# A change to a kernel

A Trainium2 kernel in raw Bass. Each change is traced through the code before it is run; then its result is given, and at the end why.

## The inputs

From the reference program:

~~~python
D_MODEL = 1024
BATCH = 1
SEQ = 256
DEPTH = 1
GRID_W = 64
CTX_LEN = 256
EPS = 1e-6
DN_HEADS = 4
DN_DK = 128
DN_DV = 128
DN_KEY = DN_HEADS * DN_DK
DN_VAL = DN_HEADS * DN_DV
DN_CONV = 3
CHUNK = 64
SC_WIDTH = 512
SC_CONV = 3
FN_GROUPS = 4
FN_GROUP_DIM = 128
FN_WIDTH = FN_GROUPS * FN_GROUP_DIM
N_BRANCH = 3
D_FF = ((8 * D_MODEL // 3 + 255) // 256) * 256
IN_SIZES = (2 * DN_KEY + DN_VAL, DN_VAL, 4 * DN_HEADS, 3 * SC_WIDTH, FN_WIDTH)
N_IN = 2 * DN_KEY + DN_VAL + DN_VAL + 4 * DN_HEADS + 3 * SC_WIDTH + FN_WIDTH
DEPTH_2 = 2
HEAD_DIM = 64
ROPE_BASE = 10000.0
CHUNK_2 = 128
D_RET = D_MODEL // 2
D_MLSTM = D_MODEL // 2
H_RET = D_RET // HEAD_DIM
H_MLSTM = D_MLSTM // HEAD_DIM
CONV_W = 3
AB_IN = 4 * D_RET + 4 * D_MLSTM + 4 * H_MLSTM
AB_SPLITS = tuple(int(s) for s in np.cumsum([D_RET] * 4 + [D_MLSTM] * 4))
H_ATTN = D_MODEL // HEAD_DIM
H_KV = 4
GQA_G = H_ATTN // H_KV
WINDOW = 128
BLK = 128
ATTN_IN = D_MODEL + 2 * H_KV * HEAD_DIM
def setup_inputs(seed=0):
    out = dict(first_inputs(seed))
    for name, value in second_inputs(seed + 1).items():
        if name != "x":
            out[name + "_2"] = value
    return out
def setup_inputs(seed=0):
    import zlib
    import numpy as np
    out = dict(_drawn_inputs(seed))
    spreads = {}
    factors = {'ctx': 12.032,
     'c_ctx': 20.693,
     'norm1_g': 6.198,
     'dn_a_log': 2.978,
     'dn_onorm_g': 35.307,
     'b_gate': 8.0,
     'norm2_g': 8.0,
     'final_g': 2.683,
     'norm_w_2': 5.555,
     'ret_norm_w_2': 8.0,
     'mlstm_conv_b_2': 64.0,
     'mlstm_norm_w_2': 46.26,
     'attn_q_norm_w_2': 21.458,
     'attn_k_norm_w_2': 8.0,
     'attn_sink_2': 8.0}
    for name, (base, spread) in spreads.items():
        noise = np.random.default_rng([zlib.crc32(name.encode()), seed]).standard_normal(out[name].shape)
        drawn = base * np.exp(spread * noise) if base else spread * noise
        out[name] = jnp.asarray(drawn.astype(out[name].dtype))
    for name, factor in factors.items():
        out[name] = (out[name] * factor).astype(out[name].dtype)
    return out
~~~

## The kernel

This version passes the check below. Parts that the changes do not touch are left out, as marked.

~~~python
import numpy as np
import concourse.bass as bass
import concourse.mybir as mybir
F32 = mybir.dt.float32
F32R = mybir.dt.float32r
ALU = mybir.AluOpType
ACT = mybir.ActivationFunctionType
AX = mybir.AxisListType
P = 128
D = 1024
KD = D // P
L = 256
T = 2 * L
CH = 128
NC = T // CH
# ... lines 16 to 22 left out
GROUPS = ((0, 8), (8, 8), (16, 6))
MODS = 3 * 24
MODS_FIRST = 9
# ... lines 26 to 31 stand in the diff
                  ("sconv", 12), ("onorm", 1), ("alog", 1), ("dtb", 1), ("eps", 1), ("eps64", 1), ("lgp", 8), ("lgb", 16),
                  ("mconv", 24), ("mcb", 8), ("gateb", 1), ("gatef", 1), ("retn", 4), ("mn", 4), ("qnw", 1), ("knw", 1),
                  ("sink", 16), ("poscol", 2), ("pick", 2), ("unused", 1)):
# ... lines 35 to 43 left out
CALL, NCALL = _columns((("ident", P), ("mean_d", P), ("ones", P), ("mean_128", P), ("mean_64", P), ("big_f", P),
                        ("big_b", P)))
C1, NC1 = _columns((("lev_f", (LV - 1) * 64), ("lev_b", (LV - 1) * 64), ("id64", 64), ("dft_ch", 2 * P), ("dft_tok", 4 * L)))
# ... lines 47 to 53 stand in the diff
ALL_POOL = ("z", "scc", "sx", "sb", "fn", "mg", "mv", "mo")
def make_plan():
    tile, chunks, entries, entry_of, fences = {}, [], [], {}, []
    def add(*key):
        tile[key] = len(tile)
# ... lines 59 to 97 left out
    def mod(count=1):
        for _ in range(count):
            n = mods[0]
            if n < MODS:
                chunk("mod", n)
                direct([("modrow", n)])
            if 0 < n <= MODS:
                add("modcol", n - 1)
            mods[0] += 1
# ... lines 107 to 154 left out
    for b, (gate, y) in enumerate((("g1", "ysc"), ("g2", "yfn"))):
# ... lines 156 to 158 left out
            split("w_gate", 4 * b + j, [(gate, 2 * j), (gate, 2 * j + 1)])
        for j in range(2):
# ... lines 161 to 198 stand in the diff
    add("oss", 1)
    use([("g0", 5)])
    add("osp", 0)
    add("osp", 1)
    split("w_gate", 11, [("g0", 6), ("g0", 7)])
# ... lines 204 to 264 left out
    def front(s):
        two = (2 * s, 2 * s + 1)
# ... lines 267 to 350 left out
def build(nc, dram, out):
# ... lines 352 to 355 left out
    def sb(name, shape, at=None, dt=F32):
        n = int(np.prod(shape[1:]))
        start = words[0] if at is None else at
        assert start + n <= limit, (name, start + n, limit)
        if at is None:
            words[0] += n
        return nc.alloc_sbuf_tensor_at(name, list(shape), dt, offset=base + 4 * start)
# ... lines 363 to 368 left out
    phase_at = words[0]
# ... lines 370 to 376 left out
    tiny = sb("tiny", [P, 320])
# ... lines 378 to 389 left out
    arena = words[0]
    def S(name):
        a, b = SMALL[name]
        return small[:, a:b]
# ... lines 394 to 403 left out
    qk = sb("qk", [P, 8, T], arena)
# ... lines 405 to 408 left out
    a2 = arena + 12288
# ... lines 410 to 415 left out
    fch = sb("fch", [P, 2, 4, 2, P], a2)
    fy = sb("fy", [P, 4, L], a2 + 6696)
    sgate = sb("sgate", [P, KD, L], a2 + 2600)
    rows = sb("rows", [P, 4, T], arena + 8192)
    sqr = sb("sqr", [P, 2, T], arena + 10240)
# ... lines 421 to 435 stand in the diff
    ogate = sqh[:, :, 0:L]
    zsave = sb("zsave", [P, 4, L], h_at - 4096)
# ... lines 438 to 520 left out
    def sem(name):
        if name not in named:
            named[name] = nc.alloc_semaphore(name)
        return named[name]
    def full(eng, *key):
        eng.wait_ge(psum_full, tile[key] + 1)
    def evacuated(eng, *key):
        eng.wait_ge(bank_free[tile[key] % BANKS], tile[key] // BANKS + 1)
    def bank(*key):
        return ps[:, tile[key] % BANKS, :]
    def free(ins, *key):
        ins.then_inc(bank_free[tile[key] % BANKS], 1)
# ... lines 533 to 555 left out
    def chunk_of(s):
        return (s, (1, 0, 3, 2)[s])
    def vbf(i):
        return B["vb"][:, i].rearrange("p a b -> p (a b)")
    def softplus_act(act, link, name, r, midway=None):
        act.wait_ge(sem(name + "_x"), 1)
        link(nc.scalar.activation(r[:, 1, :], r[:, 0, :], ACT.Abs))
        nc.scalar.activation(r[:, 1, :], r[:, 1, :], ACT.Exp, scale=-1.0).then_inc(sem(name + "_e"), 1)
# ... lines 564 to 568 left out
        V = nc.vector
# ... lines 570 to 579 left out
    def scan_dve(dve, src, dst, op, start, done):
        V = nc.vector
        for d in range(2):
            rr = slice(32 * d, 32 * d + 32)
            turn = 1 if d == 0 else -1
            for c in range(NC):
                tk = slice(CH * c, CH * c + CH)
# ... lines 587 to 605 left out
    def _(sp):
# ... lines 607 to 610 left out
        for n, ch in enumerate(chunks):
# ... lines 612 to 617 left out
            src = dram[ch["name"]][ch["i"]]
            sp.dma_start(raw[n % RAW][:, 0:src.shape[1]], src).then_inc(landed[n % RAW], 16)
# ... lines 620 to 632 left out
    def _(pool):
        link = linker(pool, "pool", pool_own)
        def lo(e):
            if entries[e]["by"]:
                pool.wait_ge(hi_ready, e + 1)
                nc.gpsimd.tensor_tensor(wl[e % SPLIT][:, 0:entries[e]["words"]], part(e),
                                        wh[e % SPLIT][:, 0:entries[e]["words"]].bitcast(F32),
                                        ALU.subtract).then_inc(lo_ready[1], 1)
# ... lines 641 to 716 left out
    def _(pe):
# ... lines 718 to 720 left out
        def begin(*key):
            t = tile[key]
            assert t == nexts[0], (key, t, nexts[0])
            nexts[0] += 1
            if t >= BANKS:
                pe.wait_ge(bank_free[t % BANKS], t // BANKS)
            return ps[:, t % BANKS, :]
        def close(ins):
            ins.then_inc(psum_full, 1)
# ... lines 730 to 737 left out
        def dense(key, xh, xl, nk, cols, before=None):
# ... lines 739 to 749 left out
        def by_token(what, half):
# ... lines 751 to 754 left out
            for c in range(NC):
                b = begin(what, half, c)
                tk = slice(CH * c, CH * c + CH)
# ... lines 758 to 797 left out
        def mod(count=1):
            for _ in range(count):
                mod_one()
        def square_sum(name, k, src=sqh):
# ... lines 802 to 823 left out
        def group_sums(key, w, src, groups=range(4)):
# ... lines 825 to 835 left out
        def group_spread(key, src, heads=1):
            b = begin(*key)
            for g in range(4):
                rows = (slice(0, P),) if heads == 1 else HALF
                for e, h in enumerate(rows):
                    r = 32 * g + 16 * e
                    ins = nc.tensor.matmul(b[h, P * g:P * g + P], ident[:, r:r + 1].to_broadcast([P, h.stop - h.start]),
                                           src, start=True, stop=True)
# ... lines 844 to 852 left out
        def behind(name, m, src=sqh):
# ... lines 854 to 875 left out
        def ffn(nm, norm_name, halves, early=None, after=None):
            cols = slice(T - L * halves, T)
            xh, xl = lambda k: h_hi[:, k, cols], lambda k: h_lo[:, k, cols]
            for g, (k0, nk) in enumerate(GROUPS):
# ... lines 880 to 893 left out
                for m in range(KD):
                    dense(("fo" + nm, KD * g + m), lambda k: gh[:, k, cols], lambda k: gl[:, k, cols], nk, cols,
                          (lambda k: pe.wait_ge(sem("g_split" + nm), k0 + k + 1)) if m == 0 else None)
# ... lines 897 to 934 left out
                ins = nc.tensor.matmul(b[:, 256 * t:256 * t + 256], fnT[:, g, P * t:P * t + P], K1("dft_ch"),
                                       start=True, stop=True)
# ... lines 937 to 958 left out
        for br, (gate, y, src) in enumerate((("g1", "ysc", scy), ("g2", "yfn", fy))):
# ... lines 960 to 962 left out
            for m in range(KD):
                if m % 4 == 0:
# ... lines 965 to 978 stand in the diff
                for i in hh:
                    r = 32 * d + i
# ... lines 981 to 993 stand in the diff
                    for hf, h in enumerate(HALF):
# ... lines 995 to 1001 stand in the diff
                    if lv == 1:
                        evacuated(pe, "X0T", n)
                    else:
                        evacuated(pe, "ZT", n, lv - 1)
                    b = begin("Y", n, lv)
# ... lines 1007 to 1011 left out
                for n in two:
# ... lines 1013 to 1023 left out
                    b = begin("Z", n, lv)
                    for i in hh:
                        for h in HALF:
                            ins = nc.tensor.matmul(b[h, 64 * i:64 * i + 64], Yc[h, n % 2, i, :],
                                                   Tmc[h, n % 2, i, :], start=True, stop=True)
                    close(ins)
                for n in two:
                    if lat and lv == 1:
                        tk = slice(CH * cs[n % 2], CH * cs[n % 2] + CH)
                        b = begin("KQ", n)
                        for i in hh:
# ... lines 1035 to 1040 stand in the diff
            for i in hh:
                for d, b in enumerate(bs):
                    near, far = HALF[d], HALF[1 - d]
                    ins = nc.tensor.matmul(b[near, 64 * i:64 * i + 64], B["A"][far, d, i, near],
# ... lines 1045 to 1050 stand in the diff
            bs = [begin("ZT", n, LV - 1) for n in two]
            for i in hh:
                for d, b in enumerate(bs):
                    near = HALF[d]
                    ins = nc.tensor.matmul(b[near, 64 * i:64 * i + 64], Tmc[near, d, i, :], Yc[near, d, i, :],
                                           start=True, stop=True)
# ... lines 1057 to 1102 stand in the diff
            group_sums(("oss", i), CA("mean_128")[:, 0:32], vbf(i))
        for m in range(5, KD):
            hdense(("g0", m), LAT)
# ... lines 1106 to 1128 left out
        for what, src, x in (("rswq", "rq", lq), ("rswk", "rk", lk)):
# ... lines 1130 to 1146 left out
        def scores(what, key, c):
            b = [begin(what, key, e) for e in range(2)]
            tk = slice(CH * c, CH * c + CH)
# ... lines 1150 to 1222 left out
        def rows_of(s):
            cc = chunk_of(s)
            lines = [slice(32 * d, 32 * d + 32) for d in range(2)]
            tk = [slice(CH * c, CH * c + CH) for c in cc]
# ... lines 1227 to 1388 left out
    def _(act):
        link = linker(act, "act", act_own)
        A = nc.scalar.activation
        eps = S("eps")
        modn = [0]
        def hi(e):
# ... lines 1395 to 1399 left out
            A(wh[e % SPLIT][:, 0:x["words"]], part(e), ACT.Copy).then_inc(hi_ready, 1)
        ahead = splitter(hi)
        def mod(count=1):
            for _ in range(count):
                n = modn[0]
                modn[0] += 1
                if n < MODS:
                    full(act, "modrow", n)
                    free(A(modrow[:, n % 2, :], bank("modrow", n)[:, 0:256], ACT.Copy), "modrow", n)
        def square(name, k, nm_res, dst=sqh):
# ... lines 1410 to 1420 left out
        def behind(name, m, of, nm_res, dst=sqh):
# ... lines 1422 to 1425 left out
        def shift(name, nidx, nm_res):
            lay, sec = nidx // 2, 3 * (nidx % 2)
            for k in range(KD):
                act.wait_ge(sem(name + "_mul"), k + 1)
                for r, cc in nm_res:
                    v = 0 if r is res_l else 1
                    ins = A(h_hi[:, k, cc], hraw[:, k % 4, cc], ACT.Identity,
                            bias=mods[:, lay, 8 * sec + k, v:v + 1])
                ins.then_inc(sem(name + "_hi"), 1)
        def decay(d, n):
            if d + n == 0:
                act.wait_ge(sem("ctx2_in"), 32)
            if n < 8:
                A((Wd if d == 0 else Wb)[:, 4 * (n % 2) + n // 2, :], K2("dist_f" if d == 0 else "dist_b"), ACT.Exp,
                  scale=S("lgb")[:, 8 * d + n:8 * d + n + 1])
            else:
                A(QD[:, d, n - 8, :], K2("pos_f" if d == 0 else "pos_b"), ACT.Exp,
                  scale=S("lgp")[:, 2 * (n - 8) + d:2 * (n - 8) + d + 1])
        CT, LT = (res_c, slice(0, L)), (res_l, slice(L, T))
        def final_squares(k):
            A(sqh[:, k, L:T], res_l[:, k, :], ACT.Square)
            A(sqh[:, k, 0:L], res_l[:, k, :], ACT.Square, scale=S("fing")[:, k:k + 1]).then_inc(sem("b1_sq"), 1)
        def ffn(nm, halves, early=None, after=None):
            c0 = T - L * halves
            for g, (k0, nk) in enumerate(GROUPS):
# ... lines 1451 to 1454 left out
                for j in range(k0, k0 + nk + 1):
# ... lines 1456 to 1458 left out
                    if j < k0 + nk:
                        ahead("fa" + nm, j)
                        full(act, "fa" + nm, j)
                        if j >= 4:
                            act.wait_ge(sem("g_split" + nm), j - 3)
# ... lines 1464 to 1466 left out
                    if j > k0:
                        i = j - 1
                        evacuated(act, "fb" + nm, i)
                        A(gh[:, i - k0, c0:T], sil[:, i % 4, c0:T], ACT.Copy).then_inc(sem("g_hi" + nm), 1)
# ... lines 1471 to 1483 left out
        A(S("cvec"), S("cvec"), ACT.Silu).then_inc(sem("cst_ready"), 1)
# ... lines 1485 to 1491 left out
        for m in range(13):
            if m < 12:
# ... lines 1494 to 1500 left out
                lat = bank("qkv", m)[:, 0:L] if only else bank("qkv", m)[:, L:T]
                free(A(cb[:, m % 3, L + 2:L + 2 + 4 * (GRID + 1)].rearrange("p (r w) -> p r w", r=4)[:, :, 0:GRID],
                       lat.rearrange("p (r w) -> p r w", r=4), ACT.Copy), "qkv", m)
            if m >= 1:
                i = m - 1
                dst = qk[:, i, :] if i < 8 else vT[:, i - 8, :]
# ... lines 1507 to 1516 left out
        A(rows[0:64, 0, :], bank("ba", 0)[0:64, :], ACT.Identity, bias=S("dtb")[0:64, :]).then_inc(sem("dsp_x"), 1)
# ... lines 1518 to 1522 left out
        for what in ("z", "scc", "sx", "sb", "fn"):
            for i in range(4):
                if i % 2 and what != "z":
# ... lines 1526 to 1531 left out
                    A(sqr[:, m % 2, cc], qk[:, m, cc], ACT.Square).then_inc(sem("l2_sq"), 1)
# ... lines 1533 to 1554 left out
        A(tiny[:, 64:96].rearrange("p (c x) -> p c x", c=NC)[:, :, 4:8], GT[:, :, 32:36],
          ACT.Exp).then_inc(sem("eG"), 1)
# ... lines 1557 to 1571 left out
        for gate, off, dst in (("g1", 8, gate0), ("g2", 16, sgate)):
            for m in range(8):
                ahead(gate, m)
# ... lines 1575 to 1601 stand in the diff
                    h = HALF[d] if lv == LV - 1 else slice(0, P)
                    full(act, "Y", n, lv)
                    free(A(Yc[h, d], bank("Y", n, lv)[h, 0:256].rearrange("p (h e) -> p h e", h=4), ACT.Copy),
                         "Y", n, lv)
                if lv == 2 and s % 2 == 0:
                    ahead("g0", s, depth=2)
                if lat and lv == 1:
# ... lines 1609 to 1632 stand in the diff
            A(B["vb"][:, i].rearrange("p (h a) b -> p h (a b)", h=2), oacc[:, 2 * i:2 * i + 2, :],
              ACT.Square).then_inc(sem("o_sq"), 1)
# ... lines 1635 to 1640 stand in the diff
        ahead("wo", 0, depth=2)
        mod(2)
        for k in range(KD):
            evacuated(act, "ydn", k)
            A(mgh[:, k, :], merged[:, k, :], ACT.Copy).then_inc(sem("mg_hi"), 1)
# ... lines 1646 to 1655 left out
        A(rc[:, 64:P], bank("ss", "b1")[:, 64:P], ACT.Sqrt, bias=eps).then_inc(sem("fin_eps"), 1)
# ... lines 1657 to 1660 left out
        A(rfin[:], bank("sp", "b1")[:, L:T], ACT.Copy).then_inc(sem("fin_copied"), 1)
        mod(2)
        shift("b1", 2, (CT, LT))
        for what, dst, sc in (("rq", lq, 1.0), ("rk", lk, 0.125)):
# ... lines 1665 to 1670 left out
        A(tin2[:, 0:16], tin2[:, 16:32], ACT.Exp).then_inc(sem("decays"), 1)
# ... lines 1672 to 1707 left out
        def conv_silu(m):
            dst = lq[:, m, :] if m < 4 else lk[:, m - 4, :]
            act.wait_ge(sem("mconv_sum"), m + 1)
            A(dst.rearrange("p (r w) -> p r w", r=2),
              cy2[:, m % 2, 0:2 * (L + 1)].rearrange("p (r w) -> p r w", r=2)[:, :, 0:L], ACT.Silu,
              bias=S("mcb")[:, m:m + 1]).then_inc(sem("mconv_done"), 1)
# ... lines 1714 to 1733 left out
        A(scr[0:64, 0, :], scr[0:64, 1, :], ACT.Identity, bias=S("gatef")[0:64, :]).then_inc(sem("mlf_x"), 1)
# ... lines 1735 to 1746 left out
        def front(s):
            for d in range(2 if s > 0 else 0):
                n = 2 * s + d
                end = CH - 1 if d == 0 else 0
# ... lines 1751 to 1756 left out
            for d in range(2):
# ... lines 1758 to 1762 left out
                A(tin3[:, 8 * d:8 * d + 8], tin3[:, 16 + 8 * d:24 + 8 * d], ACT.Exp).then_inc(sem("mW"), 1)
        front(0)
        act.wait_ge(sem("NS_zero"), 1)
        for s in range(NC):
# ... lines 1767 to 1779 left out
            for d, c in enumerate(chunk_of(s)):
                n = 2 * s + d
                full(act, "MN", n)
                dst = mout[:, :, CH * c:CH * c + CH] if d == 0 else mback[c][:]
# ... lines 1784 to 1794 left out
        for k in range(KD):
            if k >= 4:
                act.wait_ge(sem("mout_ready"), k - 3)
            A(rmh[:, k, :], (rout if k < 4 else mout)[:, k % 4, :], ACT.Copy).then_inc(sem("rm_hi"), 1)
# ... lines 1799 to 1836 left out
        for u in range(16 + 2):
            if u == 1:
                mod(3)
            if u < 16:
# ... lines 1841 to 1846 left out
                A(t4[:, 6:8], t4[:, 8:10], ACT.Exp).then_inc(sem("e_ready"), 1)
# ... lines 1848 to 1854 left out
            if u >= 2:
                w_ = u - 2
                evacuated(act, "ao", w_)
                A(aoh[:, w_ // 2, P * (w_ % 2):P * (w_ % 2) + P], otmp[:, w_ % 2, :],
                  ACT.Copy).then_inc(sem("ao_hi"), 1)
# ... lines 1860 to 1867 left out
    def _(dve):
        link = linker(dve, "dve", dve_own)
        V = nc.vector
        modn = [0]
        def lo(e):
            if entries[e]["by"] == 0:
                dve.wait_ge(hi_ready, e + 1)
                V.tensor_tensor(wl[e % SPLIT][:, 0:entries[e]["words"]], part(e),
                                wh[e % SPLIT][:, 0:entries[e]["words"]].bitcast(F32),
                                ALU.subtract).then_inc(lo_ready[0], 1)
        ahead = splitter(lo)
        def mod(count=1):
            for _ in range(count):
                n = modn[0]
                modn[0] += 1
                if 0 < n <= MODS:
                    n -= 1
                    full(dve, "modcol", n)
                    lay, c = n // 24, n % 24
                    o = 48 * lay + 2 * c
                    bias = S("bmod")[:, o:o + 2].unsqueeze(2).to_broadcast([P, 2, 2])
                    parts = bank("modcol", n)[:, 0:256].rearrange("p (m j r) -> p m r j", m=2, j=4)[:, :, 0:2, :]
                    link(V.tensor_reduce(mods[:, lay, 2 * c:2 * c + 2, :], parts, AX.X, ALU.add))
                    free(V.tensor_tensor(mods[:, lay, 2 * c:2 * c + 2, :], mods[:, lay, 2 * c:2 * c + 2, :], bias,
                                         ALU.add), "modcol", n)
                    if c in (7, 19):
                        evacuated(dve, "modcol", n)
                        i = 2 * lay + (c == 19)
                        sec = 1 if c == 7 else 4
                        g = S("gain")[:, 8 * i:8 * i + 8].unsqueeze(2).to_broadcast([P, KD, 2])
                        link(V.scalar_tensor_tensor(coef[:, i], mods[:, lay, 8 * sec:8 * sec + 8, :], 1.0, g,
                                                    ALU.add, ALU.mult))
# ... lines 1900 to 1933 left out
        def ffn(nm, lay, halves, early=None):
            c0 = T - L * len(halves)
            for g, (k0, nk) in enumerate(GROUPS):
# ... lines 1937 to 1939 left out
                for j in range(k0, k0 + nk + 1):
# ... lines 1941 to 1950 left out
                    if j > k0:
                        i = j - 1
                        dve.wait_ge(sem("g_hi" + nm), i + 1)
                        V.tensor_tensor(gl[:, i - k0, c0:T], sil[:, i % 4, c0:T],
                                        gh[:, i - k0, c0:T].bitcast(F32), ALU.subtract).then_inc(sem("g_split" + nm), 1)
# ... lines 1956 to 1976 left out
        for m in range(12):
# ... lines 1978 to 1982 left out
            conv(cy[:, m % 2, at:], cb[:, m % 3, at:], S("dconv")[:, 3 * m:3 * m + 3], n).then_inc(sem("conv_sum"), 1)
# ... lines 1984 to 2033 left out
            free(V.tensor_tensor(scy[:, i, :], bank("sb", i)[:, 0:L], scy[:, i, :], ALU.mult), "sb", i)
# ... lines 2035 to 2054 left out
        for m in range(KD):
            evacuated(dve, "g2", m)
            full(dve, "yfn", m)
            link(V.tensor_tensor(sgate[:, m, :], bank("yfn", m)[:, 0:L], sgate[:, m, :], ALU.mult))
            free(V.tensor_tensor(merged[:, m, :], merged[:, m, :], sgate[:, m, :], ALU.add), "yfn", m)
        full(dve, "yfn", 7)
# ... lines 2061 to 2071 stand in the diff
                big = CA("big_f" if d == 0 else "big_b")
                evacuated(dve, "GR", n)
                V.tensor_tensor(tiny[:, 168 + 4 * d:172 + 4 * d], GRb[:, d, :, end],
# ... lines 2075 to 2081 stand in the diff
                dve.wait_ge(sem("D"), n + 1)
                full(dve, "KK", n)
# ... lines 2084 to 2090 stand in the diff
                    mask = K1("lev_f" if d == 0 else "lev_b")[h, 0:64].unsqueeze(1).to_broadcast([64, 4, 64])
                    ins = V.tensor_tensor(Xc[h, d, 0], B["A"][h, d, :, h], mask, ALU.mult)
                ins.then_inc(sem("x0_ready"), 1)
                for h in HALF:
                    ins = V.tensor_copy(Ac[h, d], B["A"][h, d, :, h])
                ins.then_inc(sem("blocks"), 1)
# ... lines 2097 to 2115 stand in the diff
                n, c = 2 * s + d, cs[d]
                if lat and (lv, d) == (1, 0):
                    late_decay(1)
                if lat and lv == 2:
# ... lines 2120 to 2126 stand in the diff
                if lv == 4:
                    dve.wait_ge(sem("D"), n + 1)
                    kds = tiny[:, 176 + 4 * d:180 + 4 * d].unsqueeze(2).to_broadcast([P, 4, P])
                    ins = V.tensor_tensor(B["kd"][:, d], ktok[:, c], kds, ALU.mult)
                    if not lat:
# ... lines 2132 to 2138 stand in the diff
            for lv in range(1, LV):
                if lv == 3 and s % 2 == 0:
                    ahead("g0", s, depth=2)
                for d in range(2):
# ... lines 2143 to 2149 left out
                            ins = V.tensor_tensor(B["TT"][h, d, :, h], TTc[h, d], zt[h], ALU.subtract)
                    else:
                        near, far = HALF[d], HALF[1 - d]
                        ins = V.tensor_scalar(B["TT"][near, d, :, far], zt[near], -1.0, None, ALU.mult)
                    free(ins, "ZT", n, lv)
                    if lv < LV - 1:
                        full(dve, "Z", n, lv)
                        free(V.tensor_tensor(Tmc[:, d], Tmc[:, d],
# ... lines 2158 to 2189 stand in the diff
            V.reciprocal(B["kd"][:, i, 0, :], B["kd"][:, i, 0, :]).then_inc(sem("o_inv"), 1)
        for i in range(2):
            full(dve, "osp", i)
            o = oacc[:, 2 * i:2 * i + 2, :]
            free(V.scalar_tensor_tensor(o, o, S("onorm"), bank("osp", i).rearrange("p (h t) -> p h t", h=2),
# ... lines 2195 to 2197 left out
            ahead("g0", 6 + i, depth=1)
        ahead("wo", 0, depth=2)
# ... lines 2200 to 2206 stand in the diff
            V.tensor_tensor(mgl[:, m, :], merged[:, m, :], mgh[:, m, :].bitcast(F32),
                            ALU.subtract).then_inc(sem("mg_split"), 1)
# ... lines 2209 to 2267 left out
        for s in range(NC):
# ... lines 2269 to 2272 left out
            for what, d in jobs:
                c = cc[d]
                full(dve, what, s)
                dst = rout[:, :, CH * c:CH * c + CH]
                src = bank(what, s).rearrange("p (t e) -> p t e", t=4)
# ... lines 2278 to 2342 left out
        for s in range(NC):
            for d, c in enumerate(chunk_of(s)):
                rr = slice(32 * d, 32 * d + 32)
                tk = slice(CH * c, CH * c + CH)
                end = CH * c + (CH - 1 if d == 0 else 0)
# ... lines 2348 to 2372 left out
        def weights(s):
            for g in range(2):
                for d, c in enumerate(chunk_of(s)):
                    n = 2 * s + d
                    end = CH - 1 if d == 0 else 0
                    big = CA("big_b" if d == 0 else "big_f")
# ... lines 2379 to 2444 left out
        for k in range(KD):
# ... lines 2446 to 2448 left out
            V.tensor_tensor(rml[:, k, :], (rout if k < 4 else mout)[:, k % 4, :], rmh[:, k, :].bitcast(F32),
                            ALU.subtract).then_inc(sem("rm_split"), 1)
        def project(what, lay, halves):
            for m in range(KD):
                ahead(what, m, depth=min(SPLIT, KD + 2 - m))
                full(dve, what, m)
                for r, cc in halves:
                    v = 0 if r is res_l else 1
                    src = bank(what, m)[:, cc] if len(halves) == 2 else bank(what, m)[:, 0:L]
# ... lines 2458 to 2569 left out
    for lv in range(LV - 1):
# ... lines 2571 to 2696 left out
    for nm, w1, w2 in (("0", a["w_ffn_in"][0], a["w_ffn_out"][0]), ("1", a["ffn_w_in_2"][0], a["ffn_w_out_2"][0]),
                       ("2", a["ffn_w_in_2"][1], a["ffn_w_out_2"][1])):
# ... lines 2699 to 2702 left out
def kernel(**inputs):
# ... lines 2704 to 2707 left out
    for name, a in layout({k: np.asarray(v) for k, v in inputs.items()}).items():
        a = np.ascontiguousarray(a)
        arrays["in_" + name] = a
        dram[name] = nc.dram_tensor("in_" + name, a.shape, mybir.dt.from_np(a.dtype), kind="ExternalInput").ap()
# ... lines 2712 to 2716 left out
~~~

## The check

Each version is built for the chip and then run in the instruction-level simulator with its race detector on. The run must end, and the outputs must be finite and agree with the reference within bounds. A version can fail by a data race, a semaphore race, a deadlock, NaN or inf, wrong values, a read of memory that it has not written, or a refusal by the build. The simulator fills memory that was never written with NaN and refuses most reads of bytes that still belong to an earlier tile.

## Change 1, to the kernel above

~~~diff
--- before.py
+++ after.py
@@ -26,6 +26,7 @@
 EPS = 1e-6
 BIG = 1e30
 LV = 7
+MOD_LEVELS = (1, 3, 5)
 SMALL = {}
 _n = 0
 for _name, _w in (("cvec", 32), ("bmod", 144), ("gain", 48), ("fing", 8), ("bgate", 24), ("dconv", 36),
@@ -47,7 +48,7 @@
 C2, NC2 = _columns((("rope_c", L), ("rope_s", L), ("swap", P), ("dist_f", P), ("dist_b", P),
                     ("keep_f", P), ("keep_b", P), ("pos_f", P), ("pos_b", P), ("pair", 4 * P), ("pairx", 4 * P), ("hot", 40)))
 def sprinkled(nm, j):
-    return {"1": (2, 4, 8, 10, 14, 18, 20), "2": (2,)}.get(nm, ()).count(j)
+    return {"1": (4, 10, 18), "2": (2,)}.get(nm, ()).count(j)
 RETENTION_NORM = ((), (("rss", 0),), (("rss", 1), ("rsp", 0), ("rss", 2)), (("rsp", 1), ("rss", 3), ("rsp", 2)))
 MLSTM_NORM = ((("mss", 0), ("mss", 1), ("msp", 0)),
               (("mss", 2), ("msp", 1), ("mss", 3), ("msp", 2), ("msp", 3)))
@@ -161,38 +162,49 @@
             chunk("w_scfn", 2 * b + j)
             direct([(y, 4 * j + i) for i in range(4)])
     fence()
-    for s in range(NC):
-        two = (2 * s, 2 * s + 1)
+    for s in range(NC + 1):
+        two, past = (2 * s, 2 * s + 1), (2 * s - 2, 2 * s - 1)
+        if s < NC:
+            for n in two:
+                add("GR", n)
+            for n in two:
+                add("KK", n)
+        if s == 0:
+            mod(4)
+        else:
+            for n in past:
+                add("W", n)
+            for n in past:
+                add("V", n)
+            for n in past:
+                if s > 2:
+                    add("O", n)
+        if s == NC:
+            continue
         for n in two:
-            add("GR", n)
-            add("KK", n)
-        for n in two:
-            mod(2 - n % 2)
             add("X0T", n)
-        mod()
+        for n in past:
+            if s > 0:
+                add("U", n)
         if s % 2 == 0:
             load("w_gate", 8 + s // 2, [("g0", s), ("g0", s + 1)])
-        for lv in range(1, LV):
+        for lv in range(1, LV - 1):
             for n in two:
                 add("Y", n, lv)
             for n in two:
                 add("ZT", n, lv)
-                if lv < LV - 1:
-                    add("Z", n, lv)
+                add("Z", n, lv)
             for n in two:
                 if s >= 2 and lv == 1:
                     add("KQ", n)
+            if lv in MOD_LEVELS:
+                mod()
+        for n in two:
+            add("Y", n, LV - 1)
+        mod()
+        for n in two:
+            add("ZT", n, LV - 1)
         use([("g0", s)])
-        for n in two:
-            add("W", n)
-        for n in two:
-            add("V", n)
-        for n in two:
-            if s >= 2:
-                add("O", n)
-        for n in two:
-            if s < 3:
-                add("U", n)
     split("w_gate", 10, [("g0", 4)])
     entry(KD * P, [("g0", 5)])
     add("oss", 0)
@@ -421,15 +433,16 @@
     l2c = sb("l2c", [P, 2, P], arena + 11264)
     DB = ("A", "Tm", "TT", "X", "Y", "vb", "kd")
     B = {name: sb("d_" + name, [P, 2, 4, CH], a2 + 1024 * i) for i, name in enumerate(DB)}
-    B["E"] = sb("d_E", [P, 2, 4, CH], arena + 8192)
+    E2 = (sb("d_E", [P, 2, 4, CH], arena + 8192), qk[:, 4:8, 0:L].rearrange("p i (d c) -> p d i c", d=2))
     B["aT"] = sb("d_aT", [P, 2, 4, CH], spare)
-    B["wT"] = B["A"]
-    Xc = sb("d_Xc", [P, 2, 2, 4, 64], a2 + 1024 * DB.index("X"))
+    B["wT"] = B["X"]
+    B["new"] = B["vb"]
+    Xc = sb("d_Xc", [P, 2, 2, 4, 64], phase_at + C1["dft_ch"][0])
     Tmc = sb("d_Tmc", [P, 2, 4, 64], a2 + 1024 * DB.index("Tm"))
     TTc = sb("d_TTc", [P, 2, 4, 64], a2 + 1024 * DB.index("Tm") + 512)
     Yc = sb("d_Yc", [P, 2, 4, 64], a2 + 1024 * DB.index("Y"))
     Ac = sb("d_Ac", [P, 2, 4, 64], a2 + 1024 * DB.index("Y") + 512)
-    B["qg"] = B["E"]
+    eGl = lambda s, d: tiny[:, (160, 184)[s % 2] + 4 * d:(164, 188)[s % 2] + 4 * d]
     oacc = sb("oacc", [P, 4, L], a2 + 7168)
     GRb = sb("GRb", [P, 2, 4, CH], arena + 9216)
     St = sb("St", [P, 2, 4, P], a2 + 8192)
@@ -965,14 +978,11 @@
                     w = slot("w_scfn", 2 * br + m // 4)
                 o = P * (m % 4)
                 plain((y, m), lambda k: w[:, 512 * k + o:512 * k + o + P], lambda k: src[:, k, :], 4, L)
-        for s in range(NC):
-            two = (2 * s, 2 * s + 1)
-            lat = s >= 2
+        hh = range(4)
+        def before_blocks(s):
             cs = chunk_of(s)
-            hh = range(4)
-            for n in two:
-                d, c = n % 2, cs[n % 2]
-                tk = slice(CH * c, CH * c + CH)
+            for d in range(2):
+                n, tk = 2 * s + d, slice(CH * cs[d], CH * cs[d] + CH)
                 if n == 0:
                     evacuated(pe, "gt", 0)
                 b = begin("GR", n)
@@ -981,13 +991,64 @@
                     ins = nc.tensor.matmul(b[:, P * i:P * i + P], ident[:, r:r + 1].to_broadcast([P, P]), RM[:, tk],
                                            start=True, stop=True)
                 close(ins)
+            for d in range(2):
+                n, tk = 2 * s + d, slice(CH * cs[d], CH * cs[d] + CH)
                 b = begin("KK", n)
                 for i in hh:
                     ins = nc.tensor.matmul(b[:, P * i:P * i + P], qk[:, i, tk], qk[:, i, tk],
                                            start=True, stop=True)
                 close(ins)
+        def new_values(s):
+            for n in (2 * s, 2 * s + 1):
+                pe.wait_ge(sem("kbg_ready"), n + 1)
+                evacuated(pe, "ZT", n, LV - 1)
+                b = begin("W", n)
+                for i in hh:
+                    ins = nc.tensor.matmul(b[:, P * i:P * i + P], B["X"][:, n % 2, i, :], B["TT"][:, n % 2, i, :],
+                                           start=True, stop=True)
+                close(ins)
+            for n in (2 * s, 2 * s + 1):
+                evacuated(pe, "W", n)
+                pe.wait_ge(sem("ops_ready"), n + 1)
+                if s == 0:
+                    pe.wait_ge(sem("S_zero"), 1)
+                else:
+                    evacuated(pe, "U", n - 2)
+                b = begin("V", n)
+                for i in hh:
+                    nc.tensor.matmul(b[:, P * i:P * i + P], B["TT"][:, n % 2, i, :], B["vb"][:, n % 2, i, :],
+                                     start=True, stop=False)
+                    ins = nc.tensor.matmul(b[:, P * i:P * i + P], B["wT"][:, n % 2, i, :], St[:, n % 2, i, :],
+                                           start=False, stop=True)
+                close(ins)
+            if s >= 2:
+                for n in (2 * s, 2 * s + 1):
+                    evacuated(pe, "V", n)
+                    b = begin("O", n)
+                    for i in hh:
+                        nc.tensor.matmul(b[:, P * i:P * i + P], St[:, n % 2, i, :], E2[s % 2][:, n % 2, i, :],
+                                         start=True, stop=False)
+                        ins = nc.tensor.matmul(b[:, P * i:P * i + P], B["new"][:, n % 2, i, :], B["aT"][:, n % 2, i, :],
+                                               start=False, stop=True)
+                    close(ins)
+        def state_products(s):
+            for n in (2 * s, 2 * s + 1):
+                evacuated(pe, "V", n)
+                b = begin("U", n)
+                for i in hh:
+                    ins = nc.tensor.matmul(b[:, P * i:P * i + P], B["kd"][:, n % 2, i, :], B["new"][:, n % 2, i, :],
+                                           start=True, stop=True)
+                close(ins)
+        for s in range(NC):
+            two = (2 * s, 2 * s + 1)
+            lat = s >= 2
+            cs = chunk_of(s)
+            before_blocks(s)
+            if s == 0:
+                mod(4)
+            else:
+                new_values(s - 1)
             for n in two:
-                mod(2 - n % 2)
                 pe.wait_ge(sem("x0_ready"), n + 1)
                 b = begin("X0T", n)
                 for i in hh:
@@ -995,7 +1056,8 @@
                         ins = nc.tensor.matmul(b[h, 64 * i:64 * i + 64], Xc[h, n % 2, 0, i, :],
                                                ident[h, 64 * hf:64 * hf + 64], start=True, stop=True)
                 close(ins)
-            mod()
+            if s > 0:
+                state_products(s - 1)
             for lv in range(1, LV - 1):
                 for n in two:
                     pe.wait_ge(sem("x_level"), 10 * s + 2 * (lv - 1) + n % 2 + 1)
@@ -1035,6 +1097,8 @@
                             ins = nc.tensor.matmul(b[:, P * i:P * i + P], qk[:, i, tk], qk[:, 4 + i, tk],
                                                    start=True, stop=True)
                         close(ins)
+                if lv in MOD_LEVELS:
+                    mod()
             for n in two:
                 evacuated(pe, "ZT", n, LV - 2)
             bs = [begin("Y", n, LV - 1) for n in two]
@@ -1045,6 +1109,7 @@
                                            B["TT"][far, d, i, far], start=True, stop=True)
                     if i == 3:
                         close(ins)
+            mod()
             for n in two:
                 evacuated(pe, "Y", n, LV - 1)
                 evacuated(pe, "Z", n, LV - 2)
@@ -1057,46 +1122,7 @@
                     if i == 3:
                         close(ins)
             hdense(("g0", s), LAT)
-            for n in two:
-                pe.wait_ge(sem("kbg_ready"), n + 1)
-                evacuated(pe, "ZT", n, LV - 1)
-                b = begin("W", n)
-                for i in hh:
-                    ins = nc.tensor.matmul(b[:, P * i:P * i + P], B["X"][:, n % 2, i, :], B["TT"][:, n % 2, i, :],
-                                           start=True, stop=True)
-                close(ins)
-            for n in two:
-                evacuated(pe, "W", n)
-                pe.wait_ge(sem("ops_ready"), n + 1)
-                if s == 0:
-                    pe.wait_ge(sem("S_zero"), 1)
-                else:
-                    evacuated(pe, "U", n - 2)
-                b = begin("V", n)
-                for i in hh:
-                    nc.tensor.matmul(b[:, P * i:P * i + P], B["TT"][:, n % 2, i, :], B["vb"][:, n % 2, i, :],
-                                     start=True, stop=False)
-                    ins = nc.tensor.matmul(b[:, P * i:P * i + P], B["wT"][:, n % 2, i, :], St[:, n % 2, i, :],
-                                           start=False, stop=True)
-                close(ins)
-            if lat:
-                for n in two:
-                    evacuated(pe, "V", n)
-                    b = begin("O", n)
-                    for i in hh:
-                        nc.tensor.matmul(b[:, P * i:P * i + P], St[:, n % 2, i, :], B["qg"][:, n % 2, i, :],
-                                         start=True, stop=False)
-                        ins = nc.tensor.matmul(b[:, P * i:P * i + P], B["Y"][:, n % 2, i, :], B["aT"][:, n % 2, i, :],
-                                               start=False, stop=True)
-                    close(ins)
-            if s < 3:
-                for n in two:
-                    evacuated(pe, "V", n)
-                    b = begin("U", n)
-                    for i in hh:
-                        ins = nc.tensor.matmul(b[:, P * i:P * i + P], B["kd"][:, n % 2, i, :], B["Y"][:, n % 2, i, :],
-                                               start=True, stop=True)
-                    close(ins)
+        new_values(NC - 1)
         hdense(("g0", 4), LAT)
         for i in range(2):
             pe.wait_ge(sem("o_sq"), i + 1)
@@ -1575,27 +1601,41 @@
                 full(act, gate, m)
                 free(A(dst[:, m, :], bank(gate, m)[:, 0:L], ACT.Sigmoid, bias=S("bgate")[:, off + m:off + m + 1]),
                      gate, m)
-        def open_gate(m):
+        def open_gate(m, how=ACT.Sigmoid):
             full(act, "g0", m)
-            free(A(ogate[:, m, :], bank("g0", m)[:, 0:L], ACT.Sigmoid, bias=S("bgate")[:, m:m + 1]), "g0", m)
+            free(A(ogate[:, m, :], bank("g0", m)[:, 0:L], how, bias=S("bgate")[:, m:m + 1]), "g0", m)
+        def decay_exp(s, d):
+            n = 2 * s + d
+            act.wait_ge(sem("E1"), n + 1)
+            A(tiny[:, 176 + 4 * d:180 + 4 * d], tiny[:, 168 + 4 * d:172 + 4 * d], ACT.Exp)
+            A(E2[s % 2][:, d], E2[s % 2][:, d], ACT.Exp, scale=-1.0).then_inc(sem("D"), 1)
+        def weights_out(n):
+            full(act, "W", n)
+            free(A(B["wT"][:, n % 2], bank("W", n).rearrange("p (h e) -> p h e", h=4), ACT.Copy, scale=-1.0), "W", n)
+        def values_out(n):
+            full(act, "V", n)
+            free(A(B["new"][:, n % 2], bank("V", n).rearrange("p (h e) -> p h e", h=4), ACT.Copy), "V", n)
+        evacuated(act, "yfn", 7)
         for s in range(NC):
-            cs = chunk_of(s)
             lat = s >= 2
             for d in range(2):
                 n = 2 * s + d
                 end = CH - 1 if d == 0 else 0
-                if s == 0:
-                    evacuated(act, "yfn", 7)
-                else:
-                    evacuated(act, "U", 2 * s - 1)
                 full(act, "GR", n)
                 free(A(GRb[:, d], bank("GR", n).rearrange("p (h e) -> p h e", h=4), ACT.Copy), "GR", n)
                 evacuated(act, "GR", n)
-                A(tiny[:, 160 + 4 * d:164 + 4 * d], GRb[:, d, :, end], ACT.Exp).then_inc(sem("eGl"), 1)
-                act.wait_ge(sem("E1"), n + 1)
-                A(tiny[:, 176 + 4 * d:180 + 4 * d], tiny[:, 168 + 4 * d:172 + 4 * d], ACT.Exp)
-                A(B["E"][:, d], B["E"][:, d], ACT.Exp, scale=-1.0).then_inc(sem("D"), 1)
-            mod(4)
+                if s >= 2:
+                    evacuated(act, "U", n - 4)
+                A(eGl(s, d), GRb[:, d, :, end], ACT.Exp).then_inc(sem("eGl"), 1)
+            for d in range(2):
+                decay_exp(s, d)
+                if s > 0:
+                    weights_out(2 * s - 2 + d)
+            if s == 0:
+                mod(4)
+            else:
+                for d in range(2):
+                    values_out(2 * s - 2 + d)
             for lv in range(1, LV):
                 for d in range(2):
                     n = 2 * s + d
@@ -1609,24 +1649,21 @@
                     for d in range(2):
                         n = 2 * s + d
                         act.wait_ge(sem("E2"), n - 3)
-                        A(B["E"][:, d], B["E"][:, d], ACT.Exp, scale=-1.0).then_inc(sem("DT"), 1)
+                        A(E2[s % 2][:, d], E2[s % 2][:, d], ACT.Exp, scale=-1.0).then_inc(sem("DT"), 1)
                 if lat and lv == 2:
                     for d in range(2):
                         n = 2 * s + d
                         evacuated(act, "KQ", n)
-                        A(B["E"][:, d], GRb[:, d], ACT.Exp).then_inc(sem("eGR"), 1)
-            for d in range(2):
-                n = 2 * s + d
-                full(act, "W", n)
-                free(A(B["wT"][:, d], bank("W", n).rearrange("p (h e) -> p h e", h=4), ACT.Copy, scale=-1.0),
-                     "W", n)
-            open_gate(s)
+                        A(E2[s % 2][:, d], GRb[:, d], ACT.Exp).then_inc(sem("eGR"), 1)
+                if lv in MOD_LEVELS or lv == LV - 1:
+                    mod()
+            open_gate(s, ACT.Identity)
             if s == 3:
                 ahead("g0", 4)
-            for d in range(2):
-                n = 2 * s + d
-                full(act, "V", n)
-                free(A(B["Y"][:, d], bank("V", n).rearrange("p (h e) -> p h e", h=4), ACT.Copy), "V", n)
+        for n in (6, 7):
+            weights_out(n)
+        for n in (6, 7):
+            values_out(n)
         for i in range(2):
             if i == 0:
                 evacuated(act, "O", 7)
@@ -1635,6 +1672,7 @@
         for i in range(2):
             full(act, "oss", i)
             free(A(B["kd"][:, i, 0, :], bank("oss", i)[:, 0:P], ACT.Sqrt, bias=eps), "oss", i)
+        A(ogate[:, 0:4, :], ogate[:, 0:4, :], ACT.Sigmoid)
         for m in range(4, KD):
             ahead("g0", m)
             open_gate(m)
@@ -2061,11 +2099,32 @@
         V.memset(B["TT"][:], 0.0)
         V.memset(St[:], 0.0).then_inc(sem("S_zero"), 1)
         dve.wait_ge(sem("S_zero"), 1)
+        def outputs_and_state(s):
+            if s >= 2:
+                for d in range(2):
+                    n, c = 2 * s + d, chunk_of(s)[d] - 2
+                    full(dve, "O", n)
+                    dst = oacc[:, :, CH * c:CH * c + CH]
+                    src = bank("O", n).rearrange("p (h e) -> p h e", h=4)
+                    if s == 2:
+                        free(V.tensor_copy(dst, src), "O", n)
+                    else:
+                        if d == 0:
+                            evacuated(dve, "O", 5)
+                        free(V.tensor_tensor(dst, dst, src, ALU.add), "O", n)
+            if s < 3:
+                for d in range(2):
+                    n = 2 * s + d
+                    dve.wait_ge(sem("eGl"), n + 1)
+                    full(dve, "U", n)
+                    for i in range(4):
+                        ins = V.scalar_tensor_tensor(St[:, d, i], St[:, d, i], eGl(s, d)[:, i:i + 1],
+                                                     bank("U", n)[:, P * i:P * i + P], ALU.mult, ALU.add)
+                    free(ins, "U", n)
         for s in range(NC):
             cs = chunk_of(s)
             lat = s >= 2
-            if s > 0:
-                full(dve, "U", 2 * s - 1)
+            E = E2[s % 2]
             for d in range(2):
                 n, c = 2 * s + d, cs[d]
                 end = CH - 1 if d == 0 else 0
@@ -2075,7 +2134,7 @@
                                 GT[:, c, 32 * d:32 * d + 4], ALU.subtract)
                 for i in range(4):
                     g = GT[:, c, 32 * d + i:32 * d + i + 1]
-                    ins = V.scalar_tensor_tensor(B["E"][:, d, i], GRb[:, d, i], g, big, ALU.subtract, ALU.max)
+                    ins = V.scalar_tensor_tensor(E[:, d, i], GRb[:, d, i], g, big, ALU.subtract, ALU.max)
                 ins.then_inc(sem("E1"), 1)
             for d in range(2):
                 n, c = 2 * s + d, cs[d]
@@ -2084,7 +2143,7 @@
                 for i in range(4):
                     be = GT[:, c, 64 + 4 * d + i:65 + 4 * d + i]
                     ins = V.scalar_tensor_tensor(B["A"][:, d, i], bank("KK", n)[:, P * i:P * i + P], be,
-                                                 B["E"][:, d, i], ALU.mult, ALU.mult)
+                                                 E[:, d, i], ALU.mult, ALU.mult)
                 free(ins, "KK", n)
                 evacuated(dve, "KK", n)
                 for h in HALF:
@@ -2097,19 +2156,22 @@
                 dve.wait_ge(sem("x0_ready"), n + 1)
                 idb = K1("id64").unsqueeze(1).to_broadcast([P, 4, 64])
                 V.tensor_tensor(Tmc[:, d], idb, Xc[:, d, 0], ALU.subtract).then_inc(sem("t_init"), 1)
+            if s == 0:
+                mod(4)
             for d in range(2):
                 n = 2 * s + d
                 full(dve, "X0T", n)
                 idb = K1("id64").unsqueeze(1).to_broadcast([P, 4, 64])
                 free(V.tensor_tensor(TTc[:, d], idb, bank("X0T", n)[:, 0:256].rearrange("p (h e) -> p h e", h=4),
                                      ALU.subtract), "X0T", n)
-            mod(4)
+            if s > 0:
+                outputs_and_state(s - 1)
             def late_decay(d):
                 n, c = 2 * s + d, cs[d]
                 big = CA("big_b" if d == 0 else "big_f")
                 for i in range(4):
                     g = GT[:, c, 32 * d + i:32 * d + i + 1]
-                    ins = V.scalar_tensor_tensor(B["E"][:, d, i], GRb[:, d, i], g, big, ALU.subtract, ALU.max,
+                    ins = V.scalar_tensor_tensor(E[:, d, i], GRb[:, d, i], g, big, ALU.subtract, ALU.max,
                                                  reverse0=True)
                 ins.then_inc(sem("E2"), 1)
             def beside(lv, d):
@@ -2120,7 +2182,7 @@
                     dve.wait_ge(sem("DT"), n - 3)
                     full(dve, "KQ", n)
                     free(V.tensor_tensor(B["aT"][:, d], bank("KQ", n).rearrange("p (h e) -> p h e", h=4),
-                                         B["E"][:, d], ALU.mult), "KQ", n)
+                                         E[:, d], ALU.mult), "KQ", n)
                 if lv == 3:
                     bet = GT[:, c, 64 + 4 * d:68 + 4 * d].unsqueeze(2).to_broadcast([P, 4, P])
                     V.tensor_tensor(B["vb"][:, d], vtok[:, c], bet, ALU.mult)
@@ -2132,7 +2194,7 @@
                         ins.then_inc(sem("ops_ready"), 1)
                 if lat and lv == 5:
                     dve.wait_ge(sem("eGR"), n - 3)
-                    V.tensor_tensor(B["qg"][:, d], qk[:, 4:8, CH * c:CH * c + CH], B["E"][:, d],
+                    V.tensor_tensor(E[:, d], qk[:, 4:8, CH * c:CH * c + CH], E[:, d],
                                     ALU.mult).then_inc(sem("ops_ready"), 1)
             if lat:
                 late_decay(0)
@@ -2158,32 +2220,14 @@
                                              bank("Z", n, lv)[:, 0:256].rearrange("p (h e) -> p h e", h=4),
                                              ALU.subtract), "Z", n, lv)
                     beside(lv, d)
+                if lv in MOD_LEVELS or lv == LV - 1:
+                    mod()
             for d in range(2):
                 n, c = 2 * s + d, cs[d]
                 full(dve, "Y", n, LV - 1)
                 bx = tiny[:, 96 + 8 * c + 4 * d:100 + 8 * c + 4 * d].unsqueeze(2).to_broadcast([P, 4, P])
                 V.tensor_tensor(B["X"][:, d], ktok[:, c], bx, ALU.mult).then_inc(sem("kbg_ready"), 1)
-            if lat:
-                for d in range(2):
-                    n, c = 2 * s + d, cs[d] - 2
-                    full(dve, "O", n)
-                    dst = oacc[:, :, CH * c:CH * c + CH]
-                    src = bank("O", n).rearrange("p (h e) -> p h e", h=4)
-                    if s == 2:
-                        free(V.tensor_copy(dst, src), "O", n)
-                    else:
-                        if d == 0:
-                            evacuated(dve, "O", 5)
-                        free(V.tensor_tensor(dst, dst, src, ALU.add), "O", n)
-            if s < 3:
-                for d in range(2):
-                    n = 2 * s + d
-                    dve.wait_ge(sem("eGl"), n + 1)
-                    full(dve, "U", n)
-                    for i in range(4):
-                        ins = V.scalar_tensor_tensor(St[:, d, i], St[:, d, i], tiny[:, 160 + 4 * d + i:161 + 4 * d + i],
-                                                     bank("U", n)[:, P * i:P * i + P], ALU.mult, ALU.add)
-                    free(ins, "U", n)
+        outputs_and_state(NC - 1)
         ahead("g0", 5)
         for i in range(2):
             evacuated(dve, "oss", i)
@@ -2200,7 +2244,7 @@
         mod(2)
         for m in range(KD):
             full(dve, "ydn", m)
-            evacuated(dve, "g0", m)
+            evacuated(dve, "g0", max(m, 4))
             link(V.tensor_tensor(ogate[:, m, :], bank("ydn", m)[:, 0:L], ogate[:, m, :], ALU.mult))
             free(V.tensor_tensor(merged[:, m, :], merged[:, m, :], ogate[:, m, :], ALU.add), "ydn", m)
             dve.wait_ge(sem("mg_hi"), m + 1)
~~~

### Trace

1. Hunks in order.
 - `MOD_LEVELS` and `sprinkled`: "1" goes from seven mod slots to three.
 - `make_plan`: tile order becomes a pipeline over `NC + 1` trips; W, V, O, U of step s-1 run inside step s.
 - Buffers: `E2` (second copy over `qk[:, 4:8, 0:L]`), `wT` over X, `new` over vb, `Xc` over `dft_ch`/`dft_tok`, `eGl` at `tiny` 160 and 184; keys `E` and `qg` go.
 - PE: `before_blocks`, `new_values`, `state_products`; mods move into the levels.
 - ACT: `open_gate` with Identity then a Sigmoid; `decay_exp`, `weights_out`, `values_out`; waits on U and the Y copies of V go.
 - DVE: `outputs_and_state` moved; `E` per step; mods moved; `full U` at step start goes; the gate wait becomes `max(m, 4)`.

2. Does the mod total agree? Old: 2+1+1 = 4 per step, 16, plus 7 sprinkled = 23. New: 4 at s=0, then levels 1, 3, 5 and the last, 4 per step, giving 20, plus 3 = 23. ACT and DVE use `lv in MOD_LEVELS or lv == LV - 1`, also four. Counts agree on all engines.

3. Does PE follow the plan (`assert t == nexts[0]`)? s=0: GR0 GR1 KK0 KK1, `mod(4)`, X0T0 X0T1, levels. s=1: GR2 GR3 KK2 KK3 W0 W1 V0 V1 X0T2 X0T3 U0 U1. s=3: past is 4, 5 and `s > 2` adds O4 O5 before X0T; PE has `if s >= 2` with argument 2. Trip 4: W6 W7 V6 V7 O6 O7, then `continue`; PE calls `new_values(NC - 1)`. Last level: Y, Y, mod, ZT, ZT on both. The order matches.

4. Can the eight rotating banks lock? Take s=3 with GR6 as 0: KK 2-3, W 4-5, V 6-7, O 8-9, X0T 10-11, U 12-13, Y 14-15, ZT/Z 16-19, KQ 20-21. Before it: g0 at -1, ZT -2 and -3, modcol -4, modrow -5, Y -6 and -7. W4 needs modcol (-4), which DVE frees in its last-level `mod()`. V5 (7) needs g0 2, freed by ACT in `open_gate(2)` before step 3. ZT (16) needs O4, which DVE frees after X0T and before its level loop. KQ (20) needs U4, freed there too. Nothing needs a later tile.

5. Do the engine orders cross? ACT at s does `decay_exp(s,0)`, W, `decay_exp(s,1)`, W, then V. `E1` on DVE depends only on GR, which PE issues before W. PE's V waits W evacuated, `ops_ready` and U of the prior step, all earlier. DVE posts `x0_ready` before it waits for X0T, and U comes only after ACT's V copies. At s=0 DVE posts `x0_ready` before `mod(4)`. The last-level mod on PE precedes ZT; its modcol needs the modrow that ACT copied at level 5. No cycle appears.

6. Is the g0 chunk able to block mods? It comes before the level-1 mod in the chunk order. ACT splits it at level 2 and DVE at level 3, neither behind the level-5 mod. The ring depth `RAW` is left out; with three buffers the order still moves.

7. `wT` on X: W n reads `B["X"]`, and `weights_out` waits `full(act, "W", n)`, so the source is consumed. The next X write waits `full(dve, "Y", n, LV - 1)` of step s, behind V(s-1) on PE. The Trainium skill states that matmuls complete in program order, so that count covers V's reads.

8. `new` on vb: V n reads vb; `values_out` writes it after `full V n`. O and U wait `evacuated(pe, "V", n)`. DVE rewrites vb at level 3, after `outputs_and_state(s - 1)` has waited for U (and for O at s=3). The final squares into vb follow `evacuated(act, "O", 7)`. Closed by those waits.

9. What did the removed U waits protect?
 - kd and aT: rewritten at levels 4 and 2, after DVE's U and O waits.
 - TT: rewritten after X0T(s), behind W and V(s-1) on PE.
 - A and Ac: rewritten after `full Y` of the last level, behind their readers.
 - GRb: DVE's s-1 reads precede `x0_ready` or `E2`; GR of step s is later on PE, and ACT waits for it.
 - St: U(s-1) follows V and O(s-1); V(s) waits `evacuated(pe, "U", n - 2)`.
Each has a successor.

10. `E2`: step 2's product lives in E2[0] until O4, O5 run in step 3, and step 3 writes E2[1]. Is `qk[:, 4:8, 0:L]` dead? KK reads heads 0:4; KQ runs only for `lat`, chunks 2 and 3, tokens 256 to 511; the query multiply also uses those. At s=3 the product writes columns 0-255 and reads 256-511: disjoint. No printed reader of the context query half remains. Each slice is [P, 4, 128] with unit inner step, legal for DVE, ACT and PE.

11. `eGl`: s=2 reuses 160, and ACT waits `evacuated(act, "U", n - 4)`: U0 and U1, the readers of the old value. DVE waits `eGl` at n+1 before reading. Slots 184-191 meet neither 168-175 nor 176-183; other uses of `tiny` above 184 are left out. For 176, DVE's level-4 read at s-1 precedes the `E1` that ACT awaits.

12. `Xc`: `dft_ch` starts at 6·64·2 + 64 = 832; Xc takes 1024 words to 1856, inside the end of `dft_tok` at 2112. The DFT readers precede yfn on PE and DVE waits `full(dve, "yfn", 7)`. The masks and `id64` lie below 832. The wait of the later constant load over this region is left out; it already had to outlive the masks, but its exact point relative to the last Xc read cannot be seen.

13. Gates: is the Sigmoid's read of ogate 0:4 after ACT's own writes complete? From g0 3 at k: W6 W7 V6 V7 O6 O7 are k+1 to k+6, g0 4 is k+7, oss 0 is k+8, the same bank. PE's `begin` for oss 0 therefore waits for g0 3's release, and ACT waits `full(act, "oss", i)` before the Sigmoid. Earlier gates' banks were reused earlier still. DVE for m < 4 waits for g0 4, released by an ACT instruction after the Sigmoid; the Trainium skill gives ScalarE as strict FIFO. Values are the same: Identity with bias, then sigmoid once for 0-3, directly for 4-7.

14. Same arithmetic elsewhere? O is accumulated from `oacc` with s=2 copied and s=3 added, with `evacuated(dve, "O", 5)` kept. U for s < 3 updates St before V of the next step. The numbers are unchanged.

15. Weighing: no printed fault survives. The riskiest new access is Xc over the DFT constants, closed at its start by `full(dve, "yfn", 7)` and unseen at the later constant load; next is the in-place Sigmoid, closed by oss 0's bank. The forecast is a pass, with the remaining risk in hidden uses of `tiny` 184-191, the context half of `qk` and that load.

Verdict before the run: it passes the check (chance of passing: 71 in 100).

### Result

The version deadlocked.

~~~text
DeadlockException: Deadlock detected!
simulate(): machine quiescent with 55 timeline(s) still parked — deadlock:
  core 0 I-15659: parked on SemWait { wait: SyncWait { sync_type: semaphore, id: 105, ant_name: Some("bank_free4"), wait_mode: sem_ge_imm, wait_value: Some(33), wait_reg: None }, receive_overhead_ns: 8 }
  core 0 I-18414: parked on SemWait { wait: SyncWait { sync_type: semaphore, id: 100, ant_name: Some("psum_full"), wait_mode: sem_ge_imm, wait_value: Some(269), wait_reg: None }, receive_overhead_ns: 7 }
[cut]
~~~

## Trying a fix

The cut message gives no engine names. In `begin`, `bank_free4` at 33 means tile 268 waiting for tile 260; in `full`, `psum_full` at 269 means tile 268. Likely these are PE and DVE, eight tiles apart. At s=2 level 1 ends KQ4, KQ5, then `mod()` adds modrow and modcol, then level 2 is Y, Y, ZT4, Z4, ZT5, Z5: Z5 is eight after KQ5. DVE frees KQ5 only in `beside(2, 1)`, after `full(dve, "Z", n, lv)` for Z5, while PE cannot begin Z5. Step 4 checked KQ's own begin, not its late release. `MOD_LEVELS = (1, 3, 5)` set this off; s=3 repeats it. With DVE's release of KQ5 left where it is, a repair needs fewer than eight tiles between them. Moving the level-1 mod behind level 2 supplies that on plan and engines, leaving DVE's work in place.

~~~diff
--- before.py
+++ after.py
@@ -27,5 +27,5 @@
 BIG = 1e30
 LV = 7
-MOD_LEVELS = (1, 3, 5)
+MOD_LEVELS = (2, 3, 5)
 SMALL = {}
 _n = 0
~~~

Z5 now follows KQ5 by six tiles, and the mod behind level 2 takes the KQ banks, both freed by `beside(2, d)` before DVE reaches its `mod()`. Plan, PE, ACT and DVE all read the same tuple, so four mods per step and the chunk order stay. ACT's KQ wait comes before its modrow copy and needs no mod. Remaining risk is a race or overlap hidden so far in steps 2 and 3, such as left-out uses of `tiny` or the constants. Chance of passing: 77 in 100.

The patched version passed the check.

The run confirms that moving one mod slot cures the deadlock. It does not show which engines waited, and the patched version was not run on a chip. That tiles 260 and 268 are KQ5 and Z5 cannot be counted from the printed lines, since part of the plan before these steps is left out; the cycle between those two tiles does stand in printed lines. "fewer than eight tiles between them" is off by one: the failing order has seven between, and with DVE's release left where it is the distance itself must be below eight. The patch keeps the count of mods and only gives up the slot after level 1. No other printed place needs mending.

## Why change 1 failed

Tiles take the eight banks in turn, as `tile[key] % BANKS` shows, and `begin` waits for the release of the tile eight places earlier. An engine must therefore be able to release that earlier tile without waiting for the tile that takes its bank or for any later one, since PE begins the tiles in order.

Before the change no mod stood between KQ and level 2, so the last Z of level 2 came six tiles after the second KQ and took another bank.

A chip would hang too (not run): the waits are the kernel's own, and the Trainium skill's page on debugging hangs names unsatisfiable semaphore waits.

The trace in hindsight. Step 4 went wrong. It numbered s = 3 correctly as far as "KQ 20-21", checked what KQ itself needed, and ended "Nothing needs a later tile". The two mod tiles after KQ and the whole of level 2 were never numbered. Continued, its own count puts the last Z of that level at 29, on the bank of tile 21. The lines that release that tile, under `if lat and lv == 2` in `beside`, were printed.

Step 5's "No cycle appears" fails for the same reason: it followed the engines through the start of the step and the last-level mod, not the level-1 mod. Step 2 showed only that the mod counts agree, which says nothing about where the two tiles fall in the bank rotation. Step 15's "no printed fault survives" is therefore false too; it ranked the constants under Xc and the Sigmoid as the risks and left the bank rotation out.

To carry over. When tiles are inserted into a fixed rotation of PSUM banks, find again, for each late-released tile, the tile that reuses its bank, and check that its release does not come after a wait for that reusing tile or for any later one. Carry the count past the insertion until the late-released tile is freed.
